# A change to a kernel

A Trainium2 kernel in raw Bass. Each change is traced through the code before it is run; then its result is given, and at the end why.

## The inputs

From the reference program:

~~~python
D_MODEL = 1024
BATCH = 1
SEQ = 512
DEPTH = 1
CHUNK = 64
Q_BLOCK = 128
CONV_DIM = D_MODEL // 2
CONV_WIDTH = 3
N_HEADS = 8
NOPE_DIM = 64
ROPE_DIM = 32
V_DIM = 64
Q_LORA = 384
KV_LORA = 256
ROPE_THETA = 10000.0
D_FF = 2816
PLE_DIM = 256
EPS = 1e-6
QK_DIM = NOPE_DIM + ROPE_DIM
SPLIT_SIZES = (CONV_DIM, CONV_DIM, CONV_DIM, Q_LORA, KV_LORA, ROPE_DIM, D_MODEL, D_MODEL)
N_IN = CONV_DIM * 3 + Q_LORA + KV_LORA + ROPE_DIM + 2 * D_MODEL
DEPTH_2 = 2
N_MIXERS = 3
EXPAND = 2
D_INNER = EXPAND * D_MODEL
GLA_HEADS = 4
GLA_DK = D_MODEL // GLA_HEADS
GLA_DV = D_INNER // GLA_HEADS
GLA_RANK = 16
GLA_GATE_NORM = 16.0
GLA_CHUNK = 64
DSA_HEADS = 16
DSA_HEAD_DIM = D_INNER // DSA_HEADS
IDX_HEADS = 8
IDX_DIM = 64
TOPK_MAX = 256
ATTN_SCALE = DSA_HEAD_DIM ** -0.5
INDEX_SCALE = (IDX_HEADS ** -0.5) * (IDX_DIM ** -0.5)
CONV_WIDTH_2 = 31
ROPE_THETA_2 = 500000.0
DSA_ROT_DIM = DSA_HEAD_DIM // 4
IDX_ROT_DIM = IDX_DIM // 4
ALPHA = (2 * DEPTH_2) ** 0.25
NORM_EPS = 1e-5
def setup_inputs(seed=0):
    out = dict(first_inputs(seed))
    for name, value in second_inputs(seed + 1).items():
        if name != "x":
            out[name + "_2"] = value
    return out
def setup_inputs(seed=0):
    import zlib
    import numpy as np
    out = dict(_drawn_inputs(seed))
    spreads = {}
    factors = {'g_q_lat': 8.0,
     'g_kv_lat': 7.359,
     'b_ffn_conv': 7.149,
     'gla_b_a_2': 7.194,
     'gla_gn_g_2': 8.0}
    for name, (base, spread) in spreads.items():
        noise = np.random.default_rng([zlib.crc32(name.encode()), seed]).standard_normal(out[name].shape)
        drawn = base * np.exp(spread * noise) if base else spread * noise
        out[name] = __import__('jax').numpy.asarray(drawn.astype(out[name].dtype))
    for name, factor in factors.items():
        out[name] = (out[name] * factor).astype(out[name].dtype)
    return out
~~~

## The kernel

This version passes the check below. Parts that the changes do not touch are left out, as marked.

~~~python
import numpy as np
from contextlib import ExitStack
import concourse.bass as bass
from concourse import mybir
F32 = mybir.dt.float32
F32R = mybir.dt.float32r
I32 = mybir.dt.int32
U32 = mybir.dt.uint32
ACT = mybir.ActivationFunctionType
ALU = mybir.AluOpType
P = 128
T = 512
QT = T // P
D = 1024
KD = D // P
# ... lines 16 to 20 left out
JF = DFF // P
HJ = JF // 2
# ... lines 23 to 26 left out
DI = 2048
GH, GDK, GDV, GRANK = 4, 256, 512, 16
GATE_NORM = 16.0
CHUNK = 64
DH, DHD = 16, 128
IH, ID = 8, 64
TOPK = 128
DSA_SCALE = DHD ** -0.5
INDEX_SCALE = (IH ** -0.5) * (ID ** -0.5)
ALPHA = 4 ** 0.25
NORM_EPS = 1e-5
MASKED = -1.0e30
TAKEN = -3.0e38
STAGES = [("lat", 6), ("mla", NH), ("conv", 3 * JC), ("mix", 3 * KD), ("wo", KD), ("res1", 2),
# ... lines 41 to 47 stand in the diff
for _name, _count in STAGES:
    U0[_name] = _n
    _n += _count
# ... lines 51 to 56 stand in the diff
             ("ln_g_2", 2 * KD), ("ln_b_2", 2 * KD)]
G0 = {}
_n = 0
for _name, _count in GAIN_COLS:
# ... lines 61 to 74 left out
    def __init__(self, sem, names, n=1):
        self.sem, self.names, self.n = sem, names, n
# ... lines 77 to 80 left out
    def at(self, name, i=0):
        return i * self.per + (self.credit + self.names.index(name) + 1)
    def done(self, ins, name):
        assert self.names[self.next] == name, (self.names[self.next], name)
        self.next = (self.next + 1) % self.per
        ins.then_inc(self.sem, 1)
# ... lines 87 to 89 left out
GLA_BANK = [(5, 0), (6, 0), (6, q_span(1)[1]), (5, q_span(0)[1])]
GLA_PACK = [sum(T - P * m for m in range(j)) for j in range(QT)]
GLA_AT = sum(T - P * m for m in range(QT))
def build(nc, ins, out):
    ctx = ExitStack()
    with ctx:
# ... lines 96 to 100 left out
        w_hi = sb("w_hi", [P, SLOTS, 8, P], F32R)
        w_lo = sb("w_lo", [P, SLOTS, 8, P], F32R)
        op_hi = sb("op_hi", [P, KD, T], F32R)
        op_lo = sb("op_lo", [P, KD, T], F32R)
        fb = sb("fb", [P, 24, T], F32)
        h = fb[:, 0:8, :]
        ebuf = fb[:, 8:16, :]
        fbuf = fb[:, 16:24, :]
        r2 = sb("r2", [P, 32 * T], F32R)
        fx = sb("fx", [P, 12, T], F32)
# ... lines 111 to 114 left out
        st = sb("st", [P, 64], F32)
        ps = [ctx.enter_context(nc.psum_tensor(f"bank{b}", [P, T], F32)) for b in range(8)]
        def const(name):
            width = dict(CONST_COLS)[name]
            return cst[:, C0[name]:C0[name] + width]
        def gcol(name, i):
            return gain[:, bass.ds(G0[name] + i, 1)]
        ident, ones = const("ident"), const("ones")[:, 0:P]
        rs, acc, sq = fx[:, 0, :], fx[:, 1, :], fx[:, 2, :]
        def pair(at, n):
            a = r2[:, at * T:(at + n) * T].rearrange("p (k t) -> p k t", t=T)
            b = r2[:, (at + n) * T:(at + 2 * n) * T].rearrange("p (k t) -> p k t", t=T)
            return a, b
# ... lines 128 to 137 left out
        p_hi, p_lo = pair(24, 2)
        p_raw = [rope_cos[:, 0, :], rope_sin[:, 0, :]]
        go_hi, go_lo = pair(0, 4)
        gv_hi, gv_lo = pair(8, 4)
# ... lines 142 to 154 stand in the diff
                return fx[:, f + block, at:at + P * (q + 1)]
            return tile
        mla_probs, dsa_probs = packed(5), packed(7)
        def mla_query_tile(hh):
            return fx[:, 8 if hh else 3, :]
        def dsa_query_tile(hh):
            return fx[:, 3 if hh else 10, :]
        landed = [sem(f"landed{r}") for r in range(RAW)]
        hi_ready = sem("hi_ready")
        split_ready = sem("split_ready")
        unit_done = sem("unit_done")
# ... lines 166 to 168 left out
        pool_held, dve_held = sem("pool_held"), sem("dve_held")
        cleared = sem("cleared")
        S = {}
        def stage(name, n, act, dve, pe):
            S[name] = {"act": Steps(sem(f"act_{name}"), act, n), "dve": Steps(sem(f"dve_{name}"), dve, n),
                       "pe": Steps(sem(f"pe_{name}"), pe, n)}
        M8 = range(KD)
# ... lines 176 to 186 left out
        def soft_act(x, late):
            return [f"{a}{x}" for a in ["e0", "e1", "n0", "n1", "e2", "e3"] + ["n2", "n3"] * (late == "act")
                    + ["h0", "h1", "h2", "h3"]]
        def soft_dve(x, chores, late):
            c = [[f"{name}{x}" for name in chore] for chore in chores]
            return ([f"m0{x}", f"m1{x}"] + c[0] + [f"r0{x}", f"m2{x}", f"m3{x}", f"r2{x}"]
                    + ([] if late == "act" else [f"n2{x}", f"r3{x}", f"n3{x}"])
# ... lines 194 to 204 stand in the diff
            stage(name, n,
                  sum([([f"qf{x}", f"kh{x}"] if x in more else []) + soft_act(x, "act")[:4] + ([f"vh{x}"] if x in more else [])
                       + soft_act(x, "act")[4:] + ([f"qh{x}"] if x in more else []) + [f"oh{x}"] for x in "ab"], []),
                  sum([soft_dve(x, MLA_CHORES if x in more else NONE, "act") + [f"ol{x}"] for x in "ab"], []),
# ... lines 209 to 220 left out
        for half in (0, 1):
# ... lines 222 to 242 left out
        for name, n in (("gla", GH - 1), ("gla_end", 1)):
            more = name == "gla"
# ... lines 245 to 264 left out
        for b in range(6):
            idx_dve += [f"sw{b}", f"qc{b}", f"ss{b}", f"qa{b}"] + ([f"lo{b}"] if b < 4 else [["kil0", "kil1"], ["kl"]][b - 4])
        pairs = [(q, x) for q in range(1, QT) for x in range(IH)]
        stage("idx", 1, idx_act + [f"rel{q}{x}" for q, x in pairs],
              idx_dve + ["vl"] + [f"sc{q}{x}" for q, x in pairs] + [f"ca{q}" for q in range(1, QT)]
# ... lines 270 to 291 stand in the diff
                before = S[ORDER[k - 1]][who]
                eng.wait_ge(before.sem, before.total)
            if who == "pe":
                used = U0[name] if name in U0 else 0
# ... lines 296 to 298 left out
            eng.sem_inc(mine.sem, mine.credit)
            for other in others:
                if other != who:
                    eng.wait_ge(S[name][other].sem, S[name][other].credit)
# ... lines 303 to 305 left out
        def _(sp):
            def load(u, r):
                sp.dma_start(raw[:, r, :], ins["weights"][bass.ds(u, 1)].rearrange("a p n -> (a p) n")).then_inc(landed[r], 16)
# ... lines 309 to 318 left out
            for i, name in enumerate(("positions", "positions_2")):
                sp.dma_start(fbuf[:, i].bitcast(I32), ins[name].broadcast_to([P, T])).then_inc(pos_in, 16)
            rounds = n // RAW
            if rounds > 1:
                with sp.Fori(1, rounds) as k:
                    for r in range(RAW):
                        sp.wait_ge(split_ready, k * RAW + (r - RAW + 1))
                        load(k * RAW + r, r)
            for u in range(max(rounds, 1) * RAW, n):
                sp.wait_ge(split_ready, u - RAW + 1)
                load(u, u % RAW)
            end = S[ORDER[-1]]
            for who in ("act", "dve", "pe"):
                sp.wait_ge(end[who].sem, end[who].total)
# ... lines 333 to 335 left out
        def _(pool):
            def split(u, k, r, free):
# ... lines 338 to 343 left out
                pool.sem_inc(pool_held, 1)
                pool.tensor_scalar(hi, raw[:, r, :], 1.0, 0.0, ALU.mult, ALU.add).then_inc(hi_ready, 1)
                pool.wait_ge(hi_ready, u + 1)
                pool.tensor_tensor(lo, raw[:, r, :], hi.bitcast(F32), ALU.subtract).then_inc(split_ready, 1)
# ... lines 348 to 358 left out
        def _(pe):
            def split_mm(o, ah, al, bh, bl, start, stop, skip=False):
                pe.matmul(o, ah, bh, start=start, stop=False, skip_group_check=skip)
                pe.matmul(o, ah, bl, start=False, stop=False, skip_group_check=skip)
                return pe.matmul(o, al, bh, start=False, stop=stop, skip_group_check=skip)
            def blocks(o, s, kbs, xh, xl, stop=True, start=True):
                for n, (kb, k) in enumerate(kbs):
                    mm = split_mm(o, w_hi[:, s, kb], w_lo[:, s, kb], xh[:, k], xl[:, k],
                                  start and n == 0, stop and n == len(kbs) - 1)
                return mm
            def unit(u, parity, bank, xh=op_hi, xl=op_lo):
                pe.wait_ge(split_ready, u + 1)
                blocks(ps[bank][:, :], parity, [(k, k) for k in range(8)], xh, xl).then_inc(unit_done, 1)
            def full_sum(bank, x=acc):
                return pe.matmul(ps[bank][:, :], ones, x, start=True, stop=True)
            def scores(z, q, x, i, kh, kl, qh, ql):
                if q >= 2:
                    pe.wait_ge(z["dve"].sem, z["dve"].at(f"m{q - 2}{x}", i))
                n = P * (q + 1)
                z["pe"].done(split_mm(ps[3 + q % 2][:, 0:n], qh[:, q * P:(q + 1) * P], ql[:, q * P:(q + 1) * P],
                                      kh[:, 0:n], kl[:, 0:n], True, True), f"s{q}{x}")
            def turn(z, q, x, i, p):
                normalised = z["act" if f"n{q}{x}" in z["act"].names else "dve"]
                pe.wait_ge(normalised.sem, normalised.at(f"n{q}{x}", i))
                if q >= 2:
                    pe.wait_ge(z["dve"].sem, z["dve"].at(f"l{q - 2}{x}", i))
                for kt in range(q + 1):
                    mm = pe.transpose(ps[5 + q % 2][:, kt * P:(kt + 1) * P], p[:, kt * P:(kt + 1) * P], ident)
                z["pe"].done(mm, f"t{q}{x}")
# ... lines 388 to 437 left out
            def split_before(d, hh, i):
                if hh:
                    return d.at("qla", i)
                return d.at("qlb", i - 1) if "qlb" in d.names else d.credit
# ... lines 442 to 455 left out
                    pe.wait_ge(a.sem, a.at("qf"))
# ... lines 457 to 567 left out
                pe.wait_ge(up_d.sem, up_d.at("lo", HJ - 2))
# ... lines 569 to 584 left out
                                    pe.wait_ge(up_d.sem, up_d.at("lo", HJ - 1))
# ... lines 586 to 620 left out
            def gla_head(name, i, last):
# ... lines 622 to 674 left out
                for m in range(KD):
# ... lines 676 to 680 left out
                    for k in range(4):
                        if m == 0:
                            pe.wait_ge(d.sem, d.at(f"ol{k}", i))
# ... lines 684 to 686 left out
                    else:
                        mm.then_inc(unit_done, 1)
# ... lines 689 to 705 left out
            before = S["ple2"]["dve"]
            a, d, z = enter(pe, "pe", "idx", ())
            u = U0["idx"]
            pe.wait_ge(split_ready, u + 1)
            pe.wait_ge(before.sem, before.at("loa", KD // 2 - 1))
            blocks(ps[0][:, :], u % 2, [(k, k) for k in range(KD - 1)], x2_hi, x2_lo, stop=False)
            pe.wait_ge(before.sem, before.at("lob", KD // 2 - 1))
            split_mm(ps[0][:, :], w_hi[:, u % 2, KD - 1], w_lo[:, u % 2, KD - 1], x2_hi[:, KD - 1], x2_lo[:, KD - 1],
                     False, True).then_inc(unit_done, 1)
            for n in range(1, 6):
                if n >= 2:
                    pe.wait_ge(a.sem, a.at(f"qf{n - 2}"))
                unit(u + n, (u + n) % 2, n % 2, x2_hi, x2_lo)
            for n, (name, width) in enumerate((("v", P), ("wi", IH))):
                c = u + 6 + n
                pe.wait_ge(split_ready, c + 1)
                for t in range(QT):
                    for k in range(KD):
                        mm = split_mm(ps[2 + n][:, t * width:(t + 1) * width], x2_hi[:, k, t * P:(t + 1) * P],
                                      x2_lo[:, k, t * P:(t + 1) * P], w_hi[:, c % 2, k, 0:width], w_lo[:, c % 2, k, 0:width],
                                      k == 0, k == KD - 1)
                mm.then_inc(unit_done, 1)
            pe.wait_ge(d.sem, d.at("kil1"))
            n = 0
            for q in range(1, QT):
                for x in range(IH):
                    if n >= 2:
                        last = divmod(n - 2, IH)
                        pe.wait_ge(a.sem, a.at(f"rel{last[0] + 1}{last[1]}"))
                    t = slice(q * P, (q + 1) * P)
                    w = P * (q + 1)
# ... lines 737 to 802 stand in the diff
            return lambda n: fx[:, sqs[n % 2], :]
        @block.scalar
        def _(act):
            def hi(steps, name, o, i_):
                steps.done(act.activation(o, i_, ACT.Copy), name)
# ... lines 808 to 827 left out
            def exponentials(z, x, i, probs, tiles):
                a, d = z["act"], z["dve"]
                for q in tiles:
                    act.wait_ge(d.sem, d.at(f"m{q}{x}", i))
                    a.done(act.activation(probs(q), probs(q), ACT.Exp, bias=st[:, 40 + q:41 + q], scale=-1.0,
                                          accum_out=st[:, 44 + q:45 + q]), f"e{q}{x}")
                if f"n{tiles[0]}{x}" not in a.names:
                    return
                act.wait_ge(d.sem, d.at(f"r{tiles[0]}{x}", i))
                for q in tiles:
                    a.done(act.activation(probs(q), probs(q), ACT.Copy, scale=st[:, 48 + q:49 + q]), f"n{q}{x}")
            def turned_high(z, x, i, pth, tiles):
                a, e = z["act"], z["pe"]
                for q in tiles:
                    n = P * (q + 1)
                    act.wait_ge(e.sem, e.at(f"t{q}{x}", i))
# ... lines 844 to 855 stand in the diff
            for m in M8:
                act.wait_ge(x_in[m // 2], 16)
                a.done(act.activation(op_hi[:, m], h[:, m], ACT.Copy, scale=gcol("g_mix_pre", m)), f"hi{m}")
                if m >= 2:
                    act.wait_ge(d.sem, d.at(f"acc{m - 2}"))
# ... lines 861 to 867 left out
            act.wait_ge(z.sem, z.at("sum"))
            root(a, "sqrt", rs, 4, D, "eps")
            a, d, z = enter(act, "act", "lat", ())
            for b in LB:
                act.wait_ge(d.sem, d.at(f"z{b}"))
                if b >= 2:
                    act.wait_ge(d.sem, d.at(f"acc{b - 2}"))
# ... lines 875 to 893 left out
            def mla_heads(name, i, i0, last):
                a, d, z = S[name]["act"], S[name]["dve"], S[name]["pe"]
                for hh, x in enumerate("ab"):
                    more = not (last and hh)
                    if more:
                        act.wait_ge(unit_done, i0 * 2 + (U0["mla"] + hh + 2))
# ... lines 900 to 905 left out
                    if more:
                        act.wait_ge(d.sem, d.at(f"qa{x}", i))
                        act.wait_ge(z.sem, z.at(f"s3{x}", i))
# ... lines 909 to 915 left out
            act.wait_ge(d.sem, d.at("qa"))
            hi(a, "qh", aq_hi[:, 0], mla_query_tile(0))
# ... lines 918 to 946 left out
            act.wait_ge(z.sem, z.at("sum"))
# ... lines 948 to 1019 left out
                act.wait_ge(z.sem, z.at("sum"))
# ... lines 1021 to 1052 left out
            def gla_head(name, i, last):
# ... lines 1054 to 1103 left out
                for b in range(4):
                    act.wait_ge(d.sem, d.at(f"oz{b}", i))
# ... lines 1106 to 1114 left out
            def layer_norm(name, k):
                a, d, z = enter(act, "act", name)
                split_p(a, k)
                act.wait_ge(z.sem, z.at("sum"))
# ... lines 1119 to 1141 left out
            def high(b):
                act.wait_ge(d.sem, d.at(f"qa{b}"))
# ... lines 1144 to 1158 left out
            a.done(act.activation(st[:, 0:QT * IH], ps[3][:, 0:QT * IH], ACT.Copy, scale=INDEX_SCALE), "wi")
            for n, (q, x) in enumerate(pairs):
                w = P * (q + 1)
                act.wait_ge(z.sem, z.at(f"s{q}{x}"))
# ... lines 1163 to 1204 stand in the diff
        def _(dve):
            def lo(steps, name, o, src, high):
                steps.done(dve.tensor_tensor(o, src, high.bitcast(F32), ALU.subtract), name)
            def mul(steps, name, o, x, y):
                steps.done(dve.tensor_tensor(o, x, y, ALU.mult), name)
            def add(steps, name, o, x, y):
                steps.done(dve.tensor_tensor(o, x, y, ALU.add), name)
            def stt(steps, name, o, x, s, y, op0, op1):
                steps.done(dve.scalar_tensor_tensor(out=o, in0=x, scalar=s, in1=y, op0=op0, op1=op1), name)
            def sync(steps, name, i=0):
                dve.wait_ge(steps.sem, steps.at(name, i))
            def at(tile, i):
                return tile[:, bass.ds(i, 1), :].rearrange("p a t -> p (a t)")
            def accumulate(steps, name, first, s, total=acc):
                if first:
                    steps.done(dve.tensor_copy(total, s), name)
                else:
                    add(steps, name, total, total, s)
            zeroed = [0]
            def clear(x):
                dve.memset(x, 0.0).then_inc(cleared, 1)
                zeroed[0] += 1
                dve.wait_ge(cleared, zeroed[0])
            def rotate(steps, step, n, i, f, tmp, table, rows, half):
                size = 2 * half
                swap = [(r + half) % size + (r - r % size) if r % 32 < size else r for r in range(32)]
                if step == "sw":
                    dve.sem_inc(dve_held, 1)
# ... lines 1233 to 1241 left out
            def softmax(z, x, i, probs, parts, bias, scale, chore):
                a, d, e = z["act"], z["dve"], z["pe"]
                def mask(q):
                    sync(e, f"s{q}{x}", i)
                    dve.sem_inc(dve_held, 1)
# ... lines 1247 to 1294 left out
            d.done(dve.tensor_scalar(turns, ang, 1.0 / (2 * np.pi), magic, ALU.mult, ALU.add), "turn")
# ... lines 1296 to 1363 left out
                def turn(step):
                    rotate(d, step, x, i, mla_query_tile(hh), fx[:, 4, :], 0, rrows[hh], ROPE // 2)
# ... lines 1366 to 1382 left out
                    def chore(k):
                        if not (last and hh):
                            mla_chore(a, d, x, 1 - hh, i, k)
                    def parts(q):
                        n = P * (q + 1)
                        return apt_lo[:, q % 2, 0:n], ps[5 + q % 2][:, 0:n], apt_hi[:, q % 2, 0:n]
# ... lines 1389 to 1682 left out
            for b in range(6):
                f = fx[:, 9 + b % 2, :]
                sync(a, f"qf{b}")
                rows, table, half = (slice(0, P), 2, ID // 8) if b < 5 else (slice(0, 32), 1, DHD // 8)
# ... lines 1687 to 1714 left out
            for q in range(1, QT):
                s = fx[:, 3 + q, 0:P * (q + 1)]
                sync(d, f"ca{q}")
                for r in range(TOPK // 8):
                    d.done(dve.max(st[:, 32:40], s), f"mx{q}_{r}")
                    sync(d, f"mx{q}_{r}")
                    d.done(dve.match_replace(s, st[:, 32:40], s, TAKEN), f"mr{q}_{r}")
                    sync(d, f"mr{q}_{r}")
# ... lines 1723 to 1784 stand in the diff
def blocks_of(w, rows, cols):
    return w[rows, cols].reshape(-1, P, w[rows, cols].shape[1]).transpose(1, 0, 2)
def weight_units(a):
    units = []
    def put(*parts):
        u = np.zeros((P, 8 * P), np.float32)
        at = 0
        for x in parts:
            x = x.reshape(P, -1)
            u[:, at:at + x.shape[1]] = x
            at += x.shape[1]
        units.append(u)
    def col(w, c, n=P):
        return blocks_of(w, slice(None), slice(c, c + n))
    def wide(w, pieces):
        x = np.zeros((w.shape[0], P), np.float32)
        for at, c, n in pieces:
# ... lines 1802 to 1840 left out
    for half in range(2):
        first = half * HJ
        if half == 0:
            blockwise([col(w, c) for j in range(2) for c in (j * P, DFF + j * P)])
            first = 2
# ... lines 1846 to 1863 left out
    for n in range(GH):
# ... lines 1865 to 1872 left out
        rows = a["gla_w_out_2"][0][n * GDV:(n + 1) * GDV]
# ... lines 1874 to 1878 left out
    c_k, c_v, c_z = DI, DI + DHD, DI + 2 * DHD
# ... lines 1880 to 1882 left out
    for b in range(4):
        put(col(w, c_qi + b * P))
    put(wide(w, [(0, c_ki, ID), (ID, c_ki, ID)]))
# ... lines 1886 to 1899 stand in the diff
    return np.stack(units)
def constants():
    c = np.zeros((P, CONSTS), np.float32)
    def put(name, x):
        c[:, C0[name]:C0[name] + x.shape[1]] = x
# ... lines 1905 to 1907 left out
    mla, causal = np.zeros((P, T), np.float32), np.zeros((P, T), np.float32)
# ... lines 1909 to 1915 left out
        half = rot // 2
# ... lines 1917 to 1929 left out
def arrays_of(a):
    def columns(x):
        return x.reshape(-1, P).T
    def turned(x):
# ... lines 1934 to 1948 left out
~~~

## The check

Each version is built for the chip and then run in the instruction-level simulator with its race detector on. The run must end, and the outputs must be finite and agree with the reference within bounds. A version can fail by a data race, a semaphore race, a deadlock, NaN or inf, wrong values, a read of memory that it has not written, or a refusal by the build. The simulator fills memory that was never written with NaN and refuses most reads of bytes that still belong to an earlier tile. The race detector takes semaphore waits and drains, with what follows from them, as order. Queue order serves between TensorE's matmuls and transposes, except in the row-tile case below; on another engine it does not order a compute instruction's write after an earlier compute instruction's read, whatever the distance. It also counts as data races, when nothing orders them, two engines on one PSUM bank and 32-partition quadrant, reads included; two matmuls from different row tiles of one tiling mode into one bank and quadrant; and two Pool instructions in which different Q7 cores both read or both write the same 16 partitions, the cores being counted from each operand's start partition. A wait on an engine's compute instruction covers its earlier compute instructions. Most reads of SBUF or PSUM bytes last written under another tensor's name are refused, padding included.

## Change 1, to the kernel above

~~~diff
--- before.py
+++ after.py
@@ -41,7 +41,7 @@
           ("up0", 2 * HJ), ("down0", 12), ("up1", 2 * HJ), ("down1", 12),
           ("ple1", KD),
           ("gla_a", 6), ("gla", 16 * (GH - 1)), ("gla_end", 12), ("ln1", 2), ("ple2", KD),
-          ("idx", 8), ("dsa_z", DH), ("dsa0", DH // 2 + 2), ("dout0", KD), ("dsa1", DH // 2 - 2), ("dout1", KD),
+          ("idx", 8), ("dsa", 3 * DH),
           ("ln2", 2), ("ple3", KD)]
 U0 = {}
 _n = 0
@@ -51,6 +51,22 @@
 UNITS = _n
 RAW = 4
 SLOTS = 2
+DSA_UNITS = (["p0", "p1"] + [f"z{n}" for n in range(DH - 1)] + ["p2", f"z{DH - 1}"] + [f"p{n}" for n in range(3, DH)]
+             + ["P0c0", "P0c1", "P1c0", "P1c1", "P0c2", "P1c2", "P0c3", "P1c3"]
+             + [f"P{n}c{c}" for n in (2, 3) for c in range(4)])
+def dsa_unit(name):
+    return U0["dsa"] + DSA_UNITS.index(name)
+DSA_PE = [("s1", 1), ("t2", 0), ("s3", 1), ("o", 0), ("t0", 1), ("s2", 1), ("t1", 1), ("t3", 1), ("s0", 2)]
+DSA_ACT = [("qf", 1), ("h3", -1), ("h2", -1), ("e0", 0), ("e1", 0), ("n0", 0), ("e3", 0), ("n1", 0), ("h0", 0), ("oh", -1),
+           ("n3", 0), ("qh", 1), ("e2", 0), ("h1", 0), ("n2", 0), ("z", 0)]
+DSA_DVE = [("l0", 1), ("ql", 2), ("r2", 1), ("ol", 0), ("l1", 1), ("m0", 2), ("m1", 2), ("l3", 1), ("l2", 1), ("sw", 3), ("r0", 2),
+           ("m3", 2), ("ss", 3), ("oz", 1), ("qc", 3), ("r3", 2), ("qa", 3), ("m2", 2)]
+DSA_LATE = range(DH // 2, DH - 4)
+def dsa_late(s):
+    return [n for n in DSA_LATE if n // 2 == DH // 4 + s]
+def dsa_slot(table, s):
+    return [f"{op}_{s + off}" for op, off in table
+            if 0 <= s + off < DH and not (op in ("oh", "ol") and s + off in DSA_LATE)]
 GAIN_COLS = [("g_mix_pre", KD), ("g_q_lat", QL // P), ("g_kv_lat", KVL // P), ("g_mix_post", KD),
              ("g_ffn_pre", KD), ("g_ffn_post", KD), ("g_ple_post", KD), ("conv_a_w", 3 * JC),
              ("conv_ffn_w", 3 * 2 * JF), ("b_ffn_conv", 2 * JF), ("gla_b_a_2", KD), ("gla_gn_g_2", DI // P),
@@ -142,13 +158,19 @@
         at_hi, at_lo = pair(16, 3)
         ga_hi, ga_lo = pair(22, 5)
         x2_hi, x2_lo = pair(0, 8)
-        oz_hi, oz_lo = op_hi, op_lo
+        def oz_hi(n):
+            return op_hi[:, n] if n < KD else x2_hi[:, n - KD]
+        def oz_lo(n):
+            return op_lo[:, n] if n < KD else x2_lo[:, n - KD]
+        def oz_from(n):
+            return fb[:, n] if n in DSA_LATE else ps[7][:, :]
         qi_hi, qi_lo = op_hi[:, 0:4], op_lo[:, 0:4]
         ki_hi, ki_lo = op_hi[:, 4:6], op_lo[:, 4:6]
-        dq_hi, dq_lo = pair(16, 1)
+        dq = [pair(16, 1), pair(30, 1)]
         dk_hi, dk_lo = pair(18, 1)
         dv_hi, dv_lo = pair(20, 1)
         dpt_hi, dpt_lo = pair(22, 4)
+        DSA_TURNED = (5, 6, 2, 5)
         def packed(f):
             def tile(q):
                 block, at = ((1, 3 * P), (2, 0), (1, 0), (0, 0))[q]
@@ -194,11 +216,8 @@
                     + c[1] + [f"l0{x}", f"l1{x}"] + c[2] + [f"l2{x}", f"l3{x}"] + c[3])
         def soft_pe(x):
             return [f"{a}{x}" for a in ("s0", "s1", "s2", "s3", "t0", "t1", "o0", "t2", "o1", "t3", "o2", "o3")]
-        def dsa_pe(x):
-            return [f"{a}{x}" for a in ("s0", "s1", "s2", "s3", "t0", "t1", "t2", "t3", "o")]
         NONE = [[]] * 4
         MLA_CHORES = [["kl", "sw"], ["vl"], ["qc", "ss"], ["qa", "ql"]]
-        DSA_CHORES = [["sw"], [], ["qc"], ["ss", "qa", "ql"]]
         stage("mla0", 1, ["qf", "kh", "vh", "qh"], ["kl", "sw", "vl", "qc", "ss", "qa", "ql"], [])
         for name, n in (("mla", NH // 2 - 1), ("mla_end", 1)):
             more = [x for x in "ab" if (name, x) != ("mla_end", "b")]
@@ -270,22 +289,18 @@
               + [f"{a}{q}_{r}" for q in range(1, QT) for r in range(TOPK // 8) for a in ("mx", "mr")]
               + [f"sel{q}" for q in range(1, QT)],
               [f"s{q}{x}" for q, x in pairs])
-        stage("dsa_z", DH // 2, ["za", "zb"], [], [])
-        stage("dsa_p", 1, ["qf", "qh"], ["sw", "qc", "ss", "qa", "ql"], [])
-        for name, n in (("dsa0", DH // 4), ("dsa1", DH // 4 - 1), ("dsa1_end", 1)):
-            more = [x for x in "ab" if (name, x) != ("dsa1_end", "b")]
-            stage(name, n,
-                  sum([([f"qf{x}"] if x in more else []) + soft_act(x, "dve") + ([f"qh{x}"] if x in more else [])
-                       for x in "ab"], []),
-                  sum([soft_dve(x, DSA_CHORES if x in more else NONE, "dve") + [f"oz{x}", f"oh{x}", f"ol{x}"] for x in "ab"], []),
-                  sum([dsa_pe(x) for x in "ab"], []))
-        for half in (0, 1):
-            stage(f"dout{half}", KD // 2, [], ["fa", "fb"] if half == 0 else ["fa", "acca", "fb", "accb"], [])
+        dsa_act = ["qf_0", "qf_1"] + [f"z_{n}" for n in range(DH - 3)] + ["qh_0"] + [f"z_{n}" for n in (DH - 3, DH - 2)]
+        for n in range(DH + 1):
+            dsa_act += [f"z_{DH - 1}" if x == "z_0" else x for x in dsa_slot(DSA_ACT, n)
+                        if x not in ("qf_0", "qf_1") and (x[:2] != "z_" or n == 0)]
+            dsa_act += [f"oh_{x}" for x in dsa_late(n - DH + 2)]
+        stage("dsa", 1, dsa_act,
+              sum([dsa_slot(DSA_DVE, n) + [f"ol_{x}" for x in dsa_late(n - DH + 3)] for n in range(-3, DH)], []) + [x for m in M8 for x in (f"f{m}", f"acc{m}")],
+              sum([dsa_slot(DSA_PE, n) for n in range(-2, DH)], []) + [f"y{m}" for m in M8 if m % 2 == 0])
         ln_stage("ln2")
         stage("ple3", KD // 2, [f"g{x}" for x in "ab"], [f"{a}{x}" for x in "ab" for a in ("e", "h")], [])
         ORDER = ["start", "lat", "mla0", "mla", "mla_end", "conv", "mix", "wo", "res1", "up0", "down0", "up1", "down1", "res2",
-                 "ple1", "res3", "gla_a", "gla", "gla_end", "ln1", "ple2", "idx", "dsa_z", "dsa_p", "dsa0", "dout0", "dsa1",
-                 "dsa1_end", "dout1", "ln2", "ple3"]
+                 "ple1", "res3", "gla_a", "gla", "gla_end", "ln1", "ple2", "idx", "dsa", "ln2", "ple3"]
         def enter(eng, who, name, others=("act", "dve", "pe")):
             k = ORDER.index(name)
             if k:
@@ -737,66 +752,113 @@
                     z.done(split_mm(ps[4 + n % 2][:, 0:w], qi_hi[:, x // 2, t], qi_lo[:, x // 2, t],
                                     ki_hi[:, x % 2, 0:w], ki_lo[:, x % 2, 0:w], True, True), f"s{q}{x}")
                     n += 1
-            a, d, z = enter(pe, "pe", "dsa_z", ())
-            with pe.Fori(0, DH // 2) as i:
-                for n, x in enumerate("ab"):
-                    pe.wait_ge(a.sem, a.at(f"z{x}", i - 1))
-                    unit(i * 2 + (U0["dsa_z"] + n), (U0["dsa_z"] + n) % 2, n, x2_hi, x2_lo)
-            def dsa_heads(name, u0, i, i0, last):
-                a, d, z = S[name]["act"], S[name]["dve"], S[name]["pe"]
-                for hh, x in enumerate("ab"):
-                    before, bi = ("b", i - 1) if hh == 0 else ("a", i)
-                    def project(piece):
-                        if last:
-                            return
-                        if piece == 0:
-                            pe.wait_ge(split_ready, i0 * 2 + (u0 + hh + 1))
-                        first, end = ((0, 3), (3, 4), (4, 5), (5, 6), (6, 8))[piece]
-                        mm = blocks(ps[hh][:, :], hh, [(k, k) for k in range(first, end)], x2_hi, x2_lo, end == 8, first == 0)
-                        if piece == 4:
-                            mm.then_inc(unit_done, 1)
-                    pe.wait_ge(d.sem, split_before(d, hh, i))
-                    z = S[name]
-                    q_hi, q_lo, k_hi, k_lo = dq_hi[:, 0], dq_lo[:, 0], dk_hi[:, 0], dk_lo[:, 0]
-                    scores(z, 0, x, i, k_hi, k_lo, q_hi, q_lo)
-                    scores(z, 1, x, i, k_hi, k_lo, q_hi, q_lo)
-                    project(0)
-                    scores(z, 2, x, i, k_hi, k_lo, q_hi, q_lo)
-                    scores(z, 3, x, i, k_hi, k_lo, q_hi, q_lo)
-                    project(1)
-                    turn(z, 0, x, i, dsa_probs(0))
-                    turn(z, 1, x, i, dsa_probs(1))
-                    project(2)
-                    turn(z, 2, x, i, dsa_probs(2))
-                    project(3)
-                    turn(z, 3, x, i, dsa_probs(3))
-                    project(4)
-                    pe.wait_ge(d.sem, d.at(f"oz{before}", bi))
-                    pe.wait_ge(d.sem, d.at(f"l3{x}", i))
-                    for kt in range(QT):
-                        c = kt * P
-                        mm = split_mm(ps[7][:, c:T], dv_hi[:, 0, c:c + P], dv_lo[:, 0, c:c + P], dpt_hi[:, kt, c:T], dpt_lo[:, kt, c:T],
-                                      kt == 0, kt == QT - 1)
-                    z["pe"].done(mm, f"o{x}")
-            enter(pe, "pe", "dsa_p")
-            for n in range(2):
-                unit(U0["dsa0"] + n, n, n, x2_hi, x2_lo)
-            for half in (0, 1):
-                name = f"dsa{half}"
-                u0 = U0[name] + (0 if half else 2)
-                rounds = DH // 4 - half
-                enter(pe, "pe", name)
-                with pe.Fori(0, rounds) as i:
-                    dsa_heads(name, u0, i, i, False)
-                if half:
-                    enter(pe, "pe", "dsa1_end")
-                    dsa_heads("dsa1_end", u0, 0, rounds, True)
-                name = f"dout{half}"
-                a, d, z = enter(pe, "pe", name)
-                with pe.Fori(0, KD // 2) as i:
-                    for m, x in enumerate("ab"):
-                        pe.wait_ge(d.sem, d.at(f"f{x}", i - 1))
-                        unit(i * 2 + (U0[name] + m), (U0[name] + m) % 2, 5 + m, oz_hi, oz_lo)
+            a, d, z = enter(pe, "pe", "dsa", ())
+            def dsa_projection(n, first, end):
+                if first == 0:
+                    pe.wait_ge(split_ready, dsa_unit(f"p{n}") + 1)
+                    if n >= 2:
+                        pe.wait_ge(a.sem, a.at(f"qf_{n - 2}"))
+                mm = blocks(ps[n % 2][:, :], dsa_unit(f"p{n}") % 2, [(k, k) for k in range(first, end)], x2_hi, x2_lo, end == 8, first == 0)
+                if end == 8:
+                    mm.then_inc(unit_done, 1)
+            def dsa_gate(n):
+                if n >= 2:
+                    pe.wait_ge(a.sem, a.at(f"z_{n - 2}"))
+                unit(dsa_unit(f"z{n}"), dsa_unit(f"z{n}") % 2, 7 if n % 2 else 2, x2_hi, x2_lo)
+            def dsa_score(q, n):
+                pe.wait_ge(d.sem, d.at(f"ql_{n}"))
+                if q >= 2:
+                    pe.wait_ge(d.sem, d.at(f"m{q - 2}_{n}"))
+                elif n:
+                    pe.wait_ge(d.sem, d.at(f"m{q + 2}_{n - 1}"))
+                w = P * (q + 1)
+                q_hi, q_lo = dq[n % 2]
+                z.done(split_mm(ps[3 + q % 2][:, 0:w], q_hi[:, 0, q * P:(q + 1) * P], q_lo[:, 0, q * P:(q + 1) * P],
+                                dk_hi[:, 0, 0:w], dk_lo[:, 0, 0:w], True, True), f"s{q}_{n}")
+            def dsa_turn(q, n):
+                pe.wait_ge(a.sem, a.at(f"n{q}_{n}"))
+                if q == 3:
+                    pe.wait_ge(d.sem, d.at(f"l0_{n}"))
+                elif n:
+                    pe.wait_ge(d.sem, d.at(f"l{(3, 1, 2)[q]}_{n - 1}"))
+                p = dsa_probs(q)
+                for kt in range(q + 1):
+                    mm = pe.transpose(ps[DSA_TURNED[q]][:, kt * P:(kt + 1) * P], p[:, kt * P:(kt + 1) * P], ident)
+                z.done(mm, f"t{q}_{n}")
+            def dsa_values(n):
+                if n == 0:
+                    pe.wait_ge(a.sem, a.at(f"z_{DH - 1}"))
+                pe.wait_ge(d.sem, d.at(f"l2_{n}"))
+                if n:
+                    pe.wait_ge(d.sem, d.at(f"oz_{n - 1}" if n - 1 in DSA_LATE else f"ol_{n - 1}"))
+                for kt in range(QT):
+                    c = kt * P
+                    mm = split_mm(ps[7][:, c:T], dv_hi[:, 0, c:c + P], dv_lo[:, 0, c:c + P], dpt_hi[:, kt, c:T], dpt_lo[:, kt, c:T],
+                                  kt == 0, kt == QT - 1)
+                z.done(mm, f"o_{n}")
+            def dsa_out(pair, c, first=0, end=8):
+                u = dsa_unit(f"P{pair}c{c}")
+                if first == 0:
+                    pe.wait_ge(split_ready, u + 1)
+                for b in range(first, end):
+                    m, k = b // 4, 4 * c + b % 4
+                    bank = (0, 3)[pair % 2] + m
+                    if b % 4 == 0 and c == 0:
+                        if pair == 0:
+                            pe.wait_ge(a.sem, a.at(f"qf_{DH - 2 + m}"))
+                        elif pair == 1:
+                            pe.wait_ge(d.sem, d.at(f"m{2 + m}_{DH - 1}"))
+                        else:
+                            pe.wait_ge(d.sem, d.at(f"f{2 * pair - 4 + m}"))
+                    if b == 0:
+                        pe.wait_ge(d.sem, d.at(f"ol_{4 * c + 3}"))
+                    mm = split_mm(ps[bank][:, :], w_hi[:, u % 2, b], w_lo[:, u % 2, b], oz_hi(k), oz_lo(k), k == 0, k == DH - 1)
+                    if b == 3 and c == 3:
+                        z.done(mm, f"y{2 * pair}")
+                if end == 8:
+                    mm.then_inc(unit_done, 1)
+            dsa_projection(0, 0, 8)
+            dsa_projection(1, 0, 8)
+            for n in range(DH - 1):
+                dsa_gate(n)
+            for s in range(-2, DH):
+                def fill(first, end):
+                    if s >= DH - 3:
+                        dsa_out(*((0, 0), (0, 1), (1, 0))[s + 3 - DH], first, end)
+                    elif s >= -1:
+                        dsa_projection(s + 3, first, end)
+                score = 0 <= s + 1 < DH
+                if score:
+                    dsa_score(1, s + 1)
+                if s >= 0:
+                    dsa_turn(2, s)
+                fill(0, 1)
+                if score:
+                    dsa_score(3, s + 1)
+                if s == DH - 1:
+                    fill(1, 8)
+                else:
+                    fill(1, 2)
+                if s >= 0:
+                    dsa_values(s)
+                if score:
+                    fill(2, 3)
+                    dsa_turn(0, s + 1)
+                    fill(3, 4)
+                    dsa_score(2, s + 1)
+                    fill(4, 6)
+                    dsa_turn(1, s + 1)
+                    fill(6, 8)
+                    if s == -1:
+                        dsa_gate(DH - 1)
+                    dsa_turn(3, s + 1)
+                if s + 2 < DH:
+                    dsa_score(0, s + 2)
+            for pair, c in ((1, 1), (0, 2), (1, 2), (0, 3), (1, 3)):
+                dsa_out(pair, c)
+            for pair in (2, 3):
+                for c in range(4):
+                    dsa_out(pair, c)
             norm_sums("ln2", 3)
             ple_gate(3, "ln2")
         def sweep(sqs):
@@ -844,12 +906,6 @@
                     if q >= 2:
                         act.wait_ge(e.sem, e.at(f"o{q - 2}{x}", i))
                     hi(a, f"h{q}{x}", pth[:, q % 2, 0:n], ps[5 + q % 2][:, 0:n])
-            def dsa_turned_high(z, x, i):
-                a, e = z["act"], z["pe"]
-                for q in range(QT):
-                    act.wait_ge(e.sem, e.at(f"t{q}{x}", i))
-                    hi(a, f"h{q}{x}", dpt_hi[:, 0:q + 1, q * P:(q + 1) * P],
-                       ps[5 + q % 2][:, 0:P * (q + 1)].rearrange("p (k t) -> p k t", t=P))
             act.wait_ge(gain_in, 16)
             a, d, z = enter(act, "act", "start")
             sqs = sweep((2, 11))
@@ -1163,42 +1219,70 @@
                 if n >= 2:
                     act.wait_ge(d.sem, d.at("sc%d%d" % pairs[n - 2]))
                 a.done(act.activation(fx[:, 7 + n % 2, 0:w], ps[4 + n % 2][:, 0:w], ACT.Relu), f"rel{q}{x}")
-            a, d, z = enter(act, "act", "dsa_z", ())
-            with act.Fori(0, DH // 2) as i:
-                for n, x in enumerate("ab"):
-                    act.wait_ge(unit_done, i * 2 + (U0["dsa_z"] + n + 1))
-                    a.done(act.activation(fb[:, bass.ds(i * 2 + n, 1), :].rearrange("p a t -> p (a t)"), ps[n][:, :], ACT.Silu), f"z{x}")
-            def dsa_heads(name, half, u0, i, i0, last):
-                a, d, z = S[name]["act"], S[name]["dve"], S[name]["pe"]
-                for hh, x in enumerate("ab"):
-                    more = not (last and hh)
-                    if more:
-                        act.wait_ge(unit_done, i0 * 2 + (u0 + hh))
-                        hi(a, f"qf{x}", dsa_query_tile(1 - hh), ps[1 - hh][:, :])
-                    exponentials(S[name], x, i, dsa_probs, (0, 1))
-                    exponentials(S[name], x, i, dsa_probs, (2, 3))
-                    dsa_turned_high(S[name], x, i)
-                    if more:
-                        act.wait_ge(d.sem, d.at(f"qa{x}", i))
-                        act.wait_ge(z.sem, z.at(f"s3{x}", i))
-                        hi(a, f"qh{x}", dq_hi[:, 0], dsa_query_tile(1 - hh))
-            a, d, z = enter(act, "act", "dsa_p")
-            act.wait_ge(unit_done, U0["dsa0"] + 1)
-            hi(a, "qf", dsa_query_tile(0), ps[0][:, :])
-            act.wait_ge(d.sem, d.at("qa"))
-            hi(a, "qh", dq_hi[:, 0], dsa_query_tile(0))
-            for half in (0, 1):
-                name = f"dsa{half}"
-                u0 = U0[name] + (0 if half else 2)
-                rounds = DH // 4 - half
-                enter(act, "act", name)
-                with act.Fori(0, rounds) as i:
-                    dsa_heads(name, half, u0, i, i, False)
-                if half:
-                    enter(act, "act", "dsa1_end")
-                    dsa_heads("dsa1_end", half, u0, 0, rounds, True)
-                name = f"dout{half}"
-                a, d, z = enter(act, "act", name)
+            a, d, z = enter(act, "act", "dsa", ())
+            def dsa_query_in(n):
+                act.wait_ge(unit_done, dsa_unit(f"p{n}") + 1)
+                if n >= 2:
+                    act.wait_ge(d.sem, d.at(f"ql_{n - 2}"))
+                hi(a, f"qf_{n}", dsa_query_tile(n % 2), ps[n % 2][:, :])
+            def dsa_query_high(n):
+                act.wait_ge(d.sem, d.at(f"qa_{n}"))
+                if n >= 2:
+                    act.wait_ge(z.sem, z.at(f"s2_{n - 2}"))
+                hi(a, f"qh_{n}", dq[n % 2][0][:, 0], dsa_query_tile(n % 2))
+            def dsa_silu(n):
+                act.wait_ge(unit_done, dsa_unit(f"z{n}") + 1)
+                a.done(act.activation(fb[:, n], ps[7 if n % 2 else 2][:, :], ACT.Silu), f"z_{n}")
+            def dsa_exp(q, n):
+                act.wait_ge(d.sem, d.at(f"m{q}_{n}"))
+                p = dsa_probs(q)
+                a.done(act.activation(p, p, ACT.Exp, bias=st[:, 40 + q:41 + q], scale=-1.0, accum_out=st[:, 44 + q:45 + q]), f"e{q}_{n}")
+            def dsa_normalise(q, n):
+                act.wait_ge(d.sem, d.at(f"r{0 if q < 2 else q}_{n}"))
+                p = dsa_probs(q)
+                a.done(act.activation(p, p, ACT.Copy, scale=st[:, 48 + q:49 + q]), f"n{q}_{n}")
+            def dsa_turned_high(q, n):
+                act.wait_ge(z.sem, z.at(f"t{q}_{n}"))
+                hi(a, f"h{q}_{n}", dpt_hi[:, 0:q + 1, q * P:(q + 1) * P],
+                   ps[DSA_TURNED[q]][:, 0:P * (q + 1)].rearrange("p (k t) -> p k t", t=P))
+            def dsa_gated_high(n):
+                act.wait_ge(d.sem, d.at(f"oz_{n}"))
+                if n >= KD:
+                    act.wait_ge(unit_done, dsa_unit(f"p{DH - 1}") + 1)
+                hi(a, f"oh_{n}", oz_hi(n), oz_from(n))
+            dsa_query_in(0)
+            dsa_query_in(1)
+            for n in range(DH - 3):
+                dsa_silu(n)
+            dsa_query_high(0)
+            for n in (DH - 3, DH - 2):
+                dsa_silu(n)
+            for s in range(DH + 1):
+                if 2 <= s + 1 < DH:
+                    dsa_query_in(s + 1)
+                if s >= 1:
+                    dsa_turned_high(3, s - 1)
+                    dsa_turned_high(2, s - 1)
+                if s < DH:
+                    dsa_exp(0, s)
+                    dsa_exp(1, s)
+                    dsa_normalise(0, s)
+                    dsa_exp(3, s)
+                    dsa_normalise(1, s)
+                    dsa_turned_high(0, s)
+                if s >= 1 and s - 1 not in DSA_LATE:
+                    dsa_gated_high(s - 1)
+                if s < DH:
+                    dsa_normalise(3, s)
+                    if s + 1 < DH:
+                        dsa_query_high(s + 1)
+                    dsa_exp(2, s)
+                    dsa_turned_high(1, s)
+                    dsa_normalise(2, s)
+                if s == 0:
+                    dsa_silu(DH - 1)
+                for n in dsa_late(s - DH + 2):
+                    dsa_gated_high(n)
             layer_norm("ln2", 3)
             ple_gate(3)
         @block.vector
@@ -1723,62 +1807,83 @@
             for q in range(1, QT):
                 s = fx[:, 3 + q, 0:P * (q + 1)]
                 d.done(dve.tensor_scalar(s, s, 0.5 * TAKEN, MASKED, ALU.is_gt, ALU.mult), f"sel{q}")
-            enter(dve, "dve", "dsa_z", ())
-            def dsa_chore(a, d, x, hh, i, k):
-                def turn(step):
-                    rotate(d, step, x, i, dsa_query_tile(hh), fx[:, 11, :], 1, slice(0, 32), DHD // 8)
-                if k == 0:
-                    sync(a, f"qf{x}", i)
-                    turn("sw")
-                elif k == 2:
-                    turn("qc")
-                elif k == 3:
-                    turn("ss")
-                    turn("qa")
-                    sync(a, f"qh{x}", i)
-                    lo(d, f"ql{x}", dq_lo[:, 0], dsa_query_tile(hh), dq_hi[:, 0])
-            def dsa_heads(name, half, i, i0, last):
-                a, d, z = S[name]["act"], S[name]["dve"], S[name]["pe"]
-                for hh, x in enumerate("ab"):
-                    def chore(k):
-                        if not (last and hh):
-                            dsa_chore(a, d, x, 1 - hh, i, k)
-                    def parts(q):
-                        t = slice(q * P, (q + 1) * P)
-                        turned = ps[5 + q % 2][:, 0:P * (q + 1)].rearrange("p (k t) -> p k t", t=P)
-                        return dpt_lo[:, 0:q + 1, t], turned, dpt_hi[:, 0:q + 1, t]
-                    softmax(S[name], x, i, dsa_probs, parts,
-                            lambda q: fx[:, 3 + q, 0:P * (q + 1)] if q else const("causal")[:, T - P:T], DSA_SCALE, chore)
-                    sync(z, f"o{x}", i)
-                    mul(d, f"oz{x}", acc, ps[7][:, :], at(fb, i0 * 2 + (hh + half * DH // 2)))
-                    sync(d, f"oz{x}", i)
-                    d.done(dve.tensor_scalar(at(oz_hi, i0 * 2 + hh), acc, 1.0, None, ALU.mult), f"oh{x}")
-                    sync(d, f"oh{x}", i)
-                    lo(d, f"ol{x}", at(oz_lo, i0 * 2 + hh), acc, at(oz_hi, i0 * 2 + hh))
-            a, d, z = enter(dve, "dve", "dsa_p")
-            for k in range(4):
-                dsa_chore(a, d, "", 0, 0, k)
-            for half in (0, 1):
-                name = f"dsa{half}"
-                rounds = DH // 4 - half
-                enter(dve, "dve", name)
-                with dve.Fori(0, rounds) as i:
-                    dsa_heads(name, half, i, i, False)
-                if half:
-                    enter(dve, "dve", "dsa1_end")
-                    dsa_heads("dsa1_end", half, 0, rounds, True)
-                name = f"dout{half}"
-                a, d, z = enter(dve, "dve", name)
-                if half:
-                    clear(acc)
-                with dve.Fori(0, KD // 2) as i:
-                    for m, x in enumerate("ab"):
-                        dve.wait_ge(unit_done, i * 2 + (U0[name] + m + 1))
-                        f = at(fbuf, i * 2 + m)
-                        add(d, f"f{x}", f, f, ps[5 + m][:, :])
-                        if half:
-                            sync(d, f"f{x}", i)
-                            add(d, f"acc{x}", acc, acc, f)
+            a, d, z = enter(dve, "dve", "dsa", ())
+            def dsa_rope(step, n):
+                if step == "sw":
+                    sync(a, f"qf_{n}")
+                elif step == "ss":
+                    sync(d, f"sw_{n}")
+                elif step == "qa":
+                    sync(d, f"qc_{n}")
+                rotate(d, step, f"_{n}", 0, dsa_query_tile(n % 2), fx[:, 11, :], 1, slice(0, 32), DHD // 8)
+            def dsa_query_low(n):
+                sync(a, f"qh_{n}")
+                lo(d, f"ql_{n}", dq[n % 2][1][:, 0], dsa_query_tile(n % 2), dq[n % 2][0][:, 0])
+            def dsa_mask(q, n):
+                sync(z, f"s{q}_{n}")
+                bias = fx[:, 3 + q, 0:P * (q + 1)] if q else const("causal")[:, T - P:T]
+                dve.sem_inc(dve_held, 1)
+                d.done(dve.tensor_tensor_reduce(out=dsa_probs(q), in0=ps[3 + q % 2][:, 0:P * (q + 1)], in1=bias, scale=-DSA_SCALE,
+                                                scalar=3.0e38, op0=ALU.add, op1=ALU.min, accum_out=st[:, 40 + q:41 + q]), f"m{q}_{n}")
+            def dsa_invert(q, w, n):
+                sync(a, f"e{q + w - 1}_{n}")
+                d.done(dve.reciprocal(st[:, 48 + q:48 + q + w], st[:, 44 + q:44 + q + w]), f"r{q}_{n}")
+            def dsa_turned_low(q, n):
+                sync(a, f"h{q}_{n}")
+                t = slice(q * P, (q + 1) * P)
+                lo(d, f"l{q}_{n}", dpt_lo[:, 0:q + 1, t], ps[DSA_TURNED[q]][:, 0:P * (q + 1)].rearrange("p (k t) -> p k t", t=P),
+                   dpt_hi[:, 0:q + 1, t])
+            def dsa_gated_low(n):
+                sync(a, f"oh_{n}")
+                lo(d, f"ol_{n}", oz_lo(n), oz_from(n), oz_hi(n))
+            for s in range(-3, DH):
+                turned, scored, rotated = 0 <= s + 1 < DH, 0 <= s + 2 < DH, 0 <= s + 3 < DH
+                if turned:
+                    dsa_turned_low(0, s + 1)
+                if scored:
+                    dsa_query_low(s + 2)
+                if turned:
+                    dsa_invert(2, 1, s + 1)
+                if s >= 0 and s not in DSA_LATE:
+                    dsa_gated_low(s)
+                if turned:
+                    dsa_turned_low(1, s + 1)
+                if scored:
+                    dsa_mask(0, s + 2)
+                    dsa_mask(1, s + 2)
+                if turned:
+                    dsa_turned_low(3, s + 1)
+                    dsa_turned_low(2, s + 1)
+                if rotated:
+                    dsa_rope("sw", s + 3)
+                if scored:
+                    dsa_invert(0, 2, s + 2)
+                    dsa_mask(3, s + 2)
+                if rotated:
+                    dsa_rope("ss", s + 3)
+                if turned:
+                    sync(z, f"o_{s + 1}")
+                    mul(d, f"oz_{s + 1}", oz_from(s + 1), ps[7][:, :], fb[:, s + 1])
+                if rotated:
+                    dsa_rope("qc", s + 3)
+                if scored:
+                    dsa_invert(3, 1, s + 2)
+                if rotated:
+                    dsa_rope("qa", s + 3)
+                if scored:
+                    dsa_mask(2, s + 2)
+                for n in dsa_late(s - DH + 3):
+                    dsa_gated_low(n)
+            for m in M8:
+                if m % 2 == 0:
+                    sync(z, f"y{m}")
+                else:
+                    dve.wait_ge(unit_done, dsa_unit(f"P{m // 2}c3") + 1)
+                add(d, f"f{m}", fbuf[:, m], fbuf[:, m], ps[(0, 3)[m // 2 % 2] + m % 2][:, :])
+                sync(d, f"f{m}")
+                accumulate(d, f"acc{m}", m == 0, fbuf[:, m])
+                if m < KD - 1:
+                    sync(d, f"acc{m}")
             layer_norm("ln2", 1)
             ple_gate(3)
     return nc
@@ -1886,14 +1991,13 @@
     put(col(w, c_k))
     put(col(w, c_v))
     put(wide(w, [(0, c_wi, IH)]))
-    for n in range(DH):
-        put(col(w, c_z + n * P))
-    for half, heads in enumerate((range(DH // 2 + 2), range(DH // 2 + 2, DH))):
-        for n in heads:
-            put(col(w, n * P))
-        rows = a["dsa_w_out_2"][0][half * D:(half + 1) * D]
-        for m in range(KD):
-            put(col(rows, m * P))
+    rows = a["dsa_w_out_2"][0]
+    for name in DSA_UNITS:
+        if name[0] in "pz":
+            put(col(w, int(name[1:]) * P + (c_z if name[0] == "z" else 0)))
+        else:
+            m, c = 2 * int(name[1]), int(name[3])
+            put(*[col(rows[4 * c * P:4 * (c + 1) * P], (m + n) * P) for n in range(2)])
     projection(a["ple_w_2"][1])
     gate(a["ple_gate_w_2"][1])
     assert len(units) == UNITS, (len(units), UNITS)
~~~

### Trace

**Step 1. Hunks in order.**
- STAGES: the seven DSA stages with units become one, `("dsa", 3 * DH)`.
- Tables: DSA_UNITS, DSA_PE/ACT/DVE, DSA_LATE and the slot generators.
- Buffers: `oz_hi(n)` goes to op or x2; `oz_from` is fb or bank 7; `dq` is doubled at r2 blocks 16-17 and 30-31; DSA_TURNED is banks 5, 6, 2, 5.
- Stage lists and ORDER.
- PE, ACT and DVE: unrolled DSA bodies replace the loops.
- Host packing of weight units.

**Step 2. Unit count and order.** Old: 16+10+8+6+8 = 48. New: 2+15+1+1+13+16 = 48, so UNITS holds. PE issues p0, p1, z0..z14. At s=-1 it issues p2, then `dsa_gate(DH - 1)` for z15. s=0..12 give p3..p15, and s=13, 14, 15 give P0c0, P0c1, P1c0. The tail is P1c1, P0c2, P1c2, P0c3, P1c3, then pairs 2 and 3. That is DSA_UNITS order, so `unit_done` counts line up. Fill pieces 0-1, 1-2, 2-3, 3-4, 4-6, 6-8 cover eight blocks; at s=15 they are 0-1 and 1-8. The host puts two 4-block columns, 2×512 = 1024 words. Block b is `m = b // 4`, k = 4c+b%4, as packed.

**Step 3. Do the `done` asserts hold?**
- PE s: s1(s+1), t2(s), s3(s+1), o(s), t0, s2, t1, t3(s+1), s0(s+2); the same as DSA_PE.
- ACT: the prelude matches qf_0, qf_1, z_0..z_12, qh_0, z_13, z_14. At n=0 the filter drops qf_1 and `z_0` becomes z_15. At s=16 only h3_15, h2_15 and oh_15 remain.
- DVE: l0, ql, r2, ol, l1, m0, m1, l3, l2, sw, r0, m3, ss, oz, qc, r3, qa, m2; equal.
- Late heads: ACT s=14 gives 8, 9 and s=15 gives 10, 11; DVE s=13 and s=14 give the same pairs.

**Step 4. Stage entry with `()`.** Old `dsa_p` waited for everyone; can ACT or PE now outrun idx? Gate 0 writes bank 2, where v lay. PE had waited on rel number 21, ACT's rel waits on sc number 19, and `vl` precedes every sc, so v's readers are done. qf_0 writes fx 10, last used by idx b=5 before any sc. qf_1 writes fx 3, while the printed top-k loop uses fx 4..6 and st 32:40. Bank 4's last rel is covered for s1_0 by ql_0, which waits on ACT's qh_0. DVE enters with the default others, so `sel` results are complete before m1_0.

**Step 5. Rotation order.** It was sw, qc, ss, qa and is now sw, ss, qc, qa. Could `rotate` wait on a later step? Its lines 1233-1241 are left out. The additions `sync(d, f"sw_{n}")` and `sync(d, f"qc_{n}")` supply the dependencies that the new order needs. fx 11 is rewritten by sw(s+3) after ql(s+2) synced on qh(s+2), which waited on qa(s+2). The residue is an unseen line only.

**Step 6. Query buffers.** qf_n rewrites its tile after `ql_{n-2}`. qh_n rewrites dq[n%2] after `s2_{n-2}`, the last score of a head in PE order. Blocks 30-31 clear dpt (22..29), dk, dv and x2; in the printed lines, only GLA's `ga` pair used them.

**Step 7. Scores and statistics.** Bank 3 goes s0, s2 and bank 4 goes s1, s3. s2 waits m0, s3 waits m1, the next s0 waits m2 and the next s1 waits m3. Probabilities: m0(n+1) follows l0_n, m1 follows l1_n, m3 follows l3_n, m2 follows l2_n; each l waits on h, which waits on the transpose. st 40..43 are rewritten only after r0, r3 and r2 synced on e1, e3 and e2. The in-place normalise waits on r, which waits on e, so the ACT read-after-write has a semaphore. The Trainium skill's Vector page warns that the DRAIN alone would not order such a chain on that engine; here every link has a wait.

**Step 8. Transposes.** Bank 5: t0_n waits l3_{n-1}, t3_n waits l0_n. Bank 6 waits l1_{n-1}; bank 2 waits l2_{n-1}. For n=0, bank 2 held z14, and ACT's n2_0 is after z_14. dpt is overwritten by h0_n only after t0_n, which PE issues after o_{n-1}. `dsa_values` waits l2, the last of l0, l1, l3, l2.

**Step 9. Bank 7 and late heads.** o_0 waits z_15. Then oz multiplies bank 7 in place with one PSUM input and fp32 output, legal under the PSUM page's rules. oh (ACT) waits oz, ol waits oh, and the next values wait `ol`, or `oz` for heads 8..11, whose product goes to fb[:, n]. o_12 waits oz_11. So no two engines meet on bank 7.

**Step 10. x2 overwritten by oz 8..15.** `act.wait_ge(unit_done, dsa_unit(f"p{DH - 1}") + 1)` precedes each such write, and all gates are before p15. ol follows oh. op_hi for heads below 8 is free: idx scores precede o_0.

**Step 11. Deadlock at the ends.** Head 12: ACT s=13 waits p15, finished in PE s=12 after t1_13, needing n1_13 and l1_12; ACT issued n1_13 before oh_12. PE s=13 at b=4 waits qf_15, which is ACT s=14 and needs p15 and ql_13. DVE s=13 waits h2_14 (ACT s=15), behind oh_8 and oh_9, whose oz are old. ACT's n2_14 needs r2_14, early in DVE s=13. DVE s=14's ol_10 needs ACT s=15's end, which needs r2_15, already issued. At s=-1, l2_0 needs t2_0 (n2_0) and ACT s=1, which needs p2 and ql_0. No cycle.

**Step 12. Output product.** Pair 0 uses banks 0/1 after qf_14/qf_15. Pair 1 uses 3/4 after m2_15/m3_15, pair 2 after f0/f1, pair 3 after f2/f3. Chunks wait ol_3, ol_7, ol_11, ol_15; ol_11 comes at the end of DVE s=14 and covers 8..11. Start is k=0, stop k=15, one group per bank. f0 waits y0 and f1 waits the unit. acc is copied at m=0, then added with syncs, so removing `clear(acc)` leaves nothing unwritten.

**Step 13. Mask arithmetic.** `scale=-DSA_SCALE`, add then min, with Exp at scale -1 and bias equal to the minimum: exp(max − score). Unselected keys carry -1e30. Consistent.

**Step 14. Weighing.** No fault found. The riskiest new access is oz 8..15 into x2, closed by the p15 `unit_done` wait; next is the rotation order, resting on unseen lines. The forecast is that the version should pass.

Verdict before the run: it passes the check (chance of passing: 85 in 100).

### Result

The version passed the check.

## Why change 1 passed

A near version failed with a data race:

~~~text
RaceCondition: Single-core race (core 0)
WRITE(r2) without proper synchronization with prior op READ(r2) which is PE instruction #7595, but this WRITE is only synchronized with PE instructions through #7586.
Prior Instruction I-5938 :  PE Matmult out=[dt.float32@bank1_set:[[512, 128], [1, 512]]] in=[dt.float32r@r2_set+2048:[[16384, 128], [1, 512]], dt.float32r@w_lo_set+1536:[[2048, 128], [1, 128]]] start_tensor_calc=False stop_tensor_calc=False tile_size=(128, 128) tile_position=(0, 0) 
[cut]
~~~

From that version to this one:

~~~diff
--- before.py
+++ after.py
@@ -1248,4 +1248,6 @@
             def dsa_gated_high(n):
                 act.wait_ge(d.sem, d.at(f"oz_{n}"))
+                if n >= KD:
+                    act.wait_ge(unit_done, dsa_unit(f"p{DH - 1}") + 1)
                 hi(a, f"oh_{n}", oz_hi(n), oz_from(n))
             dsa_query_in(0)
@@ -1281,5 +1283,4 @@
                     dsa_silu(DH - 1)
                 for n in dsa_late(s - DH + 2):
-                    act.wait_ge(unit_done, dsa_unit(f"p{DH - 1}") + 1)
                     dsa_gated_high(n)
             layer_norm("ln2", 3)
~~~

The riskiest point is that `oz_hi(n)` puts heads 8 and up in `x2_hi[:, n - KD]`, which the query projections still read. Heads 8 to 11 are in `DSA_LATE` and converted late. Heads 12 to 15 are converted in turn, and `oh_12` comes in ACT trip 13, before the late conversions of trips 14 and 15.

The near version put the p15 wait only before the late conversions, so `oh_12` had none. Its message fits exactly. The prior read is `r2_set+2048`, block 4, which is `x2_hi[:, 4]`, the target of `oh_12`. It uses `w_lo` at 1536, which is slot 1, block 4, and writes bank 1, as an odd head's projection does; the count below makes it p15. The message does not print the writer, but the count points to it. ACT had last waited on t0_13. Block 3 (three matmuls), s2_13 (three) and the third matmul of block 4 put that read nine instructions later: 7586 + 9 = 7595.

Here `if n >= KD:` guards `act.wait_ge(unit_done, dsa_unit(f"p{DH - 1}") + 1)` inside `dsa_gated_high`, so all eight such heads wait. p15 is the last reader of the old contents of x2. `ol_n` syncs on `oh_n`, so x2_lo is covered too. The rule, that a write needs a wait after an earlier read on another engine, comes from the message.

The trace in hindsight. The forecast was right. Step 10 decided it: the p15 wait precedes every write of heads 8 to 15 into x2. Step 11 correctly found that this wait closes no cycle for head 12. Step 1 miscounts: five DSA stages with units, not seven, become one in `STAGES`, as step 2's sum shows; seven is the number removed from `ORDER`. Step 13 has the sign reversed: the tile holds the negated scores and the bias is their minimum, minus the maximum score, so `scale=-1.0` gives exp(score − max), not exp(max − score). Step 4 is false where it says "DVE enters with the default others": the code is `enter(dve, "dve", "dsa", ())`. The `sel` results are instead covered by `eng.wait_ge(before.sem, before.total)`, the wait on the engine's own previous stage. Step 5 rested on the left-out body of `rotate`, and step 6's claim that "only GLA's `ga` pair used them" rested on left-out buffer lines. The pass settles the first for the simulator; of the second it shows only that the reuse of blocks 30-31 raised no report. Nothing was run on a chip.

To carry over. When a reordered pipeline reuses an input buffer for outputs, check that the wait on the buffer's last reader stands before every writer, including those issued earlier than the group deliberately delayed.
